# A change to a kernel

A Trainium2 kernel in raw Bass. Each change is traced through the code before it is run; then its result is given, and at the end why.

## The inputs

From the reference program:

~~~python
D_MODEL = 1024
BATCH = 1
SEQ = 1024
DEPTH = 2
DEC_BATCH = 8
DEC_SEQ = 1
PAST_LEN = 1024
PAGE_SIZE = 128
HEAD_DIM = 64
MIX_WIDTH = D_MODEL
N_HEADS_TOTAL = MIX_WIDTH // HEAD_DIM
H_A = N_HEADS_TOTAL // 2
H_B = N_HEADS_TOTAL // 4
H_C = N_HEADS_TOTAL - H_A - H_B
KV_A = max(1, H_A // 4)
GQA_A = H_A // KV_A
W_A = H_A * HEAD_DIM
W_B = H_B * HEAD_DIM
W_C = H_C * HEAD_DIM
KVW_A = KV_A * HEAD_DIM
L_CMP = 32
L_SEL = 64
TOP_N = 8
WINDOW = 512
Q_BLOCK = 128
RET_CHUNK = 128
ROPE_THETA = 10000.0
EPS = 1e-6
ATT_SCALE = HEAD_DIM ** -0.5
RET_KEY_SCALE = HEAD_DIM ** -0.5
FORCE_BONUS = 1e3
FOX_BIAS_CENTER = 2.5
_SPLIT_SIZES = (W_A, KVW_A, KVW_A, KVW_A, KVW_A, KVW_A, KVW_A, 3 * H_A, W_A,
                W_B, W_B, W_B, H_B, W_B,
                W_C, W_C, W_C, W_C)
D_IN = sum(_SPLIT_SIZES)
kernel_name = 'hymba_nsa_fox_retention_step'
f32 = jnp.float32
~~~

The reference program's inputs, by name, type and shape:

~~~text
x_prompt: float32 [1, 1024, 1024]
x_sample: float32 [8, 1, 1024]
cache_nsa_cmp: float32 [2, 80, 128, 2, 2, 64]
cache_nsa_slc: float32 [2, 80, 128, 2, 2, 64]
cache_fox_kv: float32 [2, 80, 128, 2, 4, 64]
cache_fox_logf: float32 [2, 80, 128, 4]
state_nsa_win: float32 [2, 8, 512, 2, 2, 64]
state_ret: float32 [2, 8, 4, 64, 64]
page_table: int32 [8, 8]
norm_w: float32 [2, 1024]
w_in: float32 [2, 1024, 3868]
fox_bf: float32 [2, 4]
nsa_q_norm: float32 [2, 64]
nsa_k_norm: float32 [2, 3, 64]
fox_q_norm: float32 [2, 64]
fox_k_norm: float32 [2, 64]
ret_gn_w: float32 [2, 256]
w_out: float32 [2, 1024, 1024]
~~~

## The kernel

This version passes the check below. Parts that the changes do not touch are left out, as marked.

~~~python
from contextlib import ExitStack
import numpy as np
import concourse.bass as bass
from concourse import mybir
F32 = mybir.dt.float32
F32R = mybir.dt.float32r
BF16 = mybir.dt.bfloat16
I32 = mybir.dt.int32
ALU = mybir.AluOpType
ACT = mybir.ActivationFunctionType
AX = mybir.AxisListType
P = 128
D = 1024
K = D // P
SEQ = 1024
# ... lines 16 to 21 left out
HD = 64
HA, HB, HC = 8, 4, 4
KV = 2
GQ = HA // KV
L_CMP, L_SEL, WINDOW = 32, 64, 512
NCMP = SEQ // L_CMP
NSEL = SEQ // L_SEL
WT = WINDOW // P
EPS = 1e-6
SCALE = HD ** -0.5
BIG = 1e30
MXH = 2 * P
SMALL = 3 * HA + HB
UNITS = []
# ... lines 36 to 40 left out
WMAX = max(u["width"] for u in UNITS)
# ... lines 42 to 46 left out
CONSTS = [("rope", (T, 2, HD)), ("mean", (T, NCMP)), ("keep", (T, NCMP)), ("bias", (T, NCMP)), ("sel_mul", (4, NSEL)),
# ... lines 48 to 53 left out
LOG_G = np.log1p(-np.exp2(-5.0 - np.arange(HC, dtype=np.float32))).astype(np.float32)
# ... lines 55 to 66 left out
    cos, sin = np.cos(ang).astype(f), np.sin(ang).astype(f)
# ... lines 68 to 70 left out
    mean = np.where(pos[:, None] // L_CMP == blk[None, :], f(1.0 / L_CMP), f(0))
# ... lines 72 to 78 left out
    decay = np.where(diff >= 0, np.exp(np.maximum(diff, 0)[None] * LOG_G[:, None, None]), 0).transpose(1, 0, 2)
    xi = np.exp((i + 1)[:, None] * LOG_G[None, :])
    zeta = np.exp((P - 1 - i)[:, None] * LOG_G[None, :])
# ... lines 82 to 89 left out
    st = {"seq_T": eq(np.arange(NB), p // 16), "seq": eq(p // 16, np.arange(NB)), "same": same,
          "suffix": -1.0 * (same & (p[:, None] >= p[None, :])), "own": eq(p % 16, np.arange(16)),
          "win0": BIG * (p[:, None] % 16 == 0), "newm": BIG * (p[:, None] % 16 != 15), "half": p[:, None] % 2,
          "g_ret": np.exp(LOG_G)[p // 4 % HC][:, None], "hown": eq(p // 4 % HC, np.arange(HC)),
          "head_of": eq(r64 % HA, np.arange(HA)), "row_seq": eq(r64 // HA, np.arange(NB)),
          "fhead_of": eq(r32 % HB, np.arange(HB)), "frow_seq": eq(r32 // HB, np.arange(NB)),
# ... lines 96 to 113 left out
def layer_plan():
# ... lines 115 to 138 left out
    for u, unit in enumerate(UNITS):
# ... lines 140 to 154 left out
        for r in range(T + 4):
# ... lines 156 to 163 left out
                                y_out=count.get(f"y_out{tiles % 2}", 0), y=count.get("y_ready", 0) if r == 0 else 0,
# ... lines 165 to 178 left out
            if 1 <= r <= T + 1:
                ys[r - 1] = add("y", u=u, r=r - 1, z=zs[r - 1], up=sig("y_ready"), wait_t=count["pe_t"], wait_o=count.get("pe_o", 0))
# ... lines 181 to 198 left out
    for k in range(K):
        add("w", u=len(UNITS), k=k, n=slices, up=sig("w_split"), wait_z=count["pe_z"], wait_f=0)
# ... lines 201 to 265 left out
        st = add("SC", it=it, z=take("z"), cs=sig("cmp_in"), e=sig("cmp_exp"), p=sig("cmp_p"))
# ... lines 267 to 275 left out
        st = add("T", it=it, kb=x, lanes=lanes, t=take("t"), hi=sig("pt_hi"))
# ... lines 277 to 281 left out
        st = it[("T", x)]
# ... lines 283 to 287 left out
        st = add("OT", it=it, t=take("t"), up=sig("att_done"))
# ... lines 289 to 291 left out
    for src, c, width in (("q", 0, 512), ("new", 512, 512), ("fq", 1024, 256), ("newf", 1280, 512), ("ret", 1792, 512),
                      ("ret", 2304, 256)):
# ... lines 294 to 300 left out
        first, fox = n, br.startswith("fox")
# ... lines 302 to 321 left out
def decoder_step(nc, x_prompt, x_sample, cache_cmp, cache_slc, cache_fox, cache_logf, state_win, state_ret,
# ... lines 323 to 333 left out
    with ExitStack() as ctx:
# ... lines 335 to 340 left out
        S = {name: ctx.enter_context(nc.semaphore(name)) for name in sorted(names)}
        fired = {}
        def hit(ins, name, by=1):
            fired[name] = fired.get(name, 0) + by
            ins.then_inc(S[name], by)
            return fired[name]
# ... lines 347 to 352 left out
        big_hi, at = place(at, "big_hi", [P, K, 1024], F32R)
        big_lo, at = place(at, "big_lo", [P, K, 1024], F32R)
        raw_at = at
        raw, at = place(at, "w_raw", [P, 3, 1024])
        region = at
        Y, at = place(at, "head_rows", [P, 2, 10 * HD])
        sq, at = place(at, "squares", [P, 7 * HD])
# ... lines 360 to 363 left out
        qT, at = place(at, "qT", [P, 4, SEQ], F32R)
        kT, at = place(at, "kT", [P, 4, SEQ], F32R)
        V, at = place(at, "V", [P, T, 2, P], F32R)
        w_at = at
        w_hi, at = place(at, "w_hi_t", [P, K, WMAX], F32R)
        w_lo, at = place(at, "w_lo_t", [P, K, WMAX], F32R)
        w_end = at
        at2 = w_at
        prob, at2 = place(at2, "prob", [P, 2, 4, SEQ])
        pt_hi, at2 = place(at2, "pt_hi_t", [P, 2, 512], F32R)
        pt_lo, at2 = place(at2, "pt_lo_t", [P, 2, 512], F32R)
        oT, at2 = place(at2, "oT", [P, 512])
        at = max(at, at2)
        at2 = region
        fin, at2 = place(at2, "fin", [P, 4, P])
        cmp_s0, at2 = place(at2, "cmp_scores", [P, 4, NCMP])
# ... lines 380 to 383 left out
        lfT, at2 = place(at2, "logf_T", [HB, SEQ])
        cT, at2 = place(at2, "decay_T", [HB, SEQ])
        at2 = unit_at
        x_t, at2 = place(at2, "x_tile", [P, 2, D])
        xn, at2 = place(at2, "xn_tile", [P, 2, D])
        x_sq, at2 = place(at2, "x_squares", [P, D])
        norm_row, at2 = place(at2, "norm_row", [P, D])
        at2 = unit_at
        rk_T, at2 = place(at2, "ret_kT", [P, P])
        rqx_T, at2 = place(at2, "ret_qxT", [P, P])
        rq_z, at2 = place(at2, "ret_q_blocks", [P, 2, P])
        rat, at2 = place(at2, "ret_scores", [P, 2, P])
        rk, at2 = place(at2, "ret_k", [P, 2, P])
        rvz, at2 = place(at2, "ret_v_blocks", [P, 2, 2, P])
        rzv, at2 = place(at2, "ret_zeta_v", [P, 2, P])
        rstate, at2 = place(at2, "ret_state", [P, P])
        ro, at2 = place(at2, "ret_out", [P, 2, P])
        ro_sq, at2 = place(at2, "ret_squares", [P, P])
        rqx, at2 = place(at2, "ret_qx", [P, 2, P])
        ret_mix, at2 = place(at2, "ret_mix", [P, 2, P])
        assert at2 <= w_at
        gated, at2 = place(unit_at, "gated", [P, T, D])
        at2 = region
        ge, at2 = place(at2, "gate_e", [P, 2, 512])
        mixl, at2 = place(at2, "mix_tile", [P, 2, 512])
        gated_s, gates_end = place(at2, "gated_s", [NB, D])
# ... lines 410 to 412 left out
        res, at2 = place(at2, "residual", [P, 2, D])
# ... lines 414 to 456 left out
        C = columns(cst, CONSTS)
# ... lines 458 to 466 left out
        gn_row = keep("gn_row", [P, HC * HD])
        bf_row = keep("bf_row", [P, HB])
        small = keep("small", [P, T + 1, SMALL])
        ag = keep("ag", [P, T + 1, 3 * HA])
# ... lines 471 to 474 left out
        kvm = keep("kv_means", [NCMP, P])
        kbr = keep("k_means_rows", [NCMP, 256])
        vb = keep("vb", [NCMP, P], F32R)
        kbT = keep("kbT", [P, 2, NCMP], F32R)
        tiny = keep("tiny", [P, 208])
        TN = columns(tiny, [("ss", (2, 8)), ("rs", (2, 8)), ("halfneg", (8,)), ("nm", (8,)), ("den", (4, 4)), ("cden", (4,)),
                            ("cnm", (4,)), ("co", (4,)), ("m8", (8,)), ("imp", (NSEL + 1,)), ("rep", (NSEL + 1,)), ("one", (1,)),
                            ("xss", (2,)), ("xrs", (2,)), ("mu", (2, 2)), ("gss", (2, 2)), ("grs", (2, 2)), ("ptmp", (8,))])
# ... lines 483 to 486 left out
        orow, at2 = place(at2, "s_out_rows", [64, 256])
        wrow, at2 = place(at2, "s_out_spread", [64, 512])
        OA, at2 = place(at2, "s_foxa", [32, 256])
        SM = columns(sm, [("nm", (8,)), ("NM", (8,)), ("dn", (8,)), ("rd", (8,)), ("NMA", (4,)), ("denA", (4,)), ("imp", (2,)),
# ... lines 491 to 498 left out
        zS = ctx.enter_context(nc.psum_tensor("z_slots", [P, 2, 2, 512], F32))
        tS = ctx.enter_context(nc.psum_tensor("t_slots", [P, 2, 512], F32))
        oS = ctx.enter_context(nc.psum_tensor("o_slots", [P, 2, 512], F32))
# ... lines 502 to 506 left out
        def heads(t, n=HD):
            return t.rearrange("p (h d) -> p h d", d=n)
        def bc(ap, axis, n):
            s = list(ap.unsqueeze(axis).shape)
            s[axis] = n
            return ap.unsqueeze(axis).to_broadcast(s)
# ... lines 513 to 523 left out
        for st in steps:
# ... lines 525 to 532 left out
        def ssc_of(st):
            H = HB if st.br.startswith("fox") else HA
            return ssc[:].rearrange("p t h -> p (t h)")[:, 0:st.toks * H].rearrange("p (t h) -> p t h", h=H)
        block = ctx.enter_context(nc.Block())
        @block.tensor
        def _(pe):
# ... lines 539 to 543 left out
            def project(st):
# ... lines 545 to 549 left out
                for k in range(K):
                    if r == 0:
                        pe.wait_ge(S["w_split"], st.slices + k + 1)
                    hi, lo = ((big_hi[:, k, r * P:(r + 1) * P], big_lo[:, k, r * P:(r + 1) * P]) if r < T
# ... lines 554 to 557 left out
            with pe.Fori(0, DEPTH) as l:
                for st in steps:
                    kd = st.kind
                    if kd in ("xt", "mt"):
                        r = st.r
                        if kd == "xt":
                            pe.wait_ge(S["xn_ready"], r + 1)
# ... lines 565 to 577 left out
                    elif kd == "out":
# ... lines 579 to 581 left out
                        if r == 0:
                            pe.wait_ge(S["w_split"], st.slices)
                        for k in range(K):
                            hi, lo = (mt_hi[:, r % 2, k, :], mt_lo[:, r % 2, k, :]) if r < T else (xs_hi[:, k, :], xs_lo[:, k, :])
# ... lines 586 to 589 left out
                    elif kd == "tr":
                        r, b = st.r, st.b
                        pe.wait_ge(S["y_ready"], st.y)
                        unit = UNITS[st.u]
                        if st.mean:
                            if r == 0:
                                wait(pe, st.mean.before)
# ... lines 597 to 646 left out
                    elif kd == "S":
# ... lines 648 to 652 left out
                        c0, c1 = it.k0 * P, (t + 1) * P
# ... lines 654 to 676 left out
                    elif kd == "PV":
# ... lines 678 to 684 left out
                        c0 = st.lanes[0] * P
# ... lines 686 to 706 left out
                    elif kd == "s_soft":
                        H = HB if st.br.startswith("fox") else HA
                        pe.wait_ge(S["s_dve"], st.nm)
# ... lines 710 to 725 left out
                    elif kd == "s_v":
                        fox = st.br.startswith("fox")
                        H, w = (HB, 256) if fox else (HA, P)
# ... lines 729 to 761 left out
        def _(act):
            A = act.activation
# ... lines 764 to 769 stand in the diff
                    kd = st.kind
                    if kd == "x":
# ... lines 772 to 777 left out
                    elif kd in ("xt", "mt"):
# ... lines 779 to 781 left out
                        for i, t in enumerate(st.t):
                            act.wait_ge(S["pe_t"], t.up)
                            if r == T:
                                out, n = xs_hi[:], NB
                            else:
# ... lines 787 to 793 stand in the diff
                        if st.k == 0:
                            if st.wait_z:
                                act.wait_ge(S["pe_z"], st.wait_z)
                            if st.wait_f:
# ... lines 798 to 812 stand in the diff
                            act.wait_ge(S["y_ready"], st.tiles - 1)
                        if st.wait_t:
                            act.wait_ge(S["pe_t"], st.wait_t)
                        if st.y_out:
# ... lines 817 to 823 stand in the diff
                            done(A(Y[0:n, b, 0:384], zS[0:n, z.s, 0, 0:384], ACT.Copy), *z.free)
                            w = 256
# ... lines 826 to 832 stand in the diff
                        kind = UNITS[st.u]["kind"]
                        act.wait_ge(S["pe_t"], st.t[0].up)
# ... lines 835 to 871 stand in the diff
                        n = (t + 1 - it.k0) * P
                        slot = (st.p - 1) % 8
                        if it.t_before and st.a == 0:
                            act.wait_ge(S["pe_t"], it.t_before)
                        if it.ot_before and st.a == 0:
                            act.wait_ge(S["att_done"], it.ot_before)
# ... lines 878 to 887 stand in the diff
                        act.wait_ge(S["pe_t"], st.t.up)
# ... lines 889 to 926 stand in the diff
                act.sem_inc(S["ends"], 1)
                act.wait_ge(S["next_layer"], l + 1)
        @block.vector
        def _(dve):
            TT, TS, STT, CP = dve.tensor_tensor, dve.tensor_scalar, dve.scalar_tensor_tensor, dve.tensor_copy
# ... lines 932 to 937 stand in the diff
                done(CP(idx_u[:, :, 0], idx_f[:]), name)
# ... lines 939 to 945 stand in the diff
            def reduce(out, in_, op=ALU.add, name="dve_step", value=None):
                done(dve.tensor_reduce(out=out, in_=in_, op=op, axis=AX.X), name, value)
            done(dve.memset(TN["one"], 1.0), "pro_dve")
            done(dve.memset(TN["halfneg"], -0.5), "pro_dve")
# ... lines 950 to 957 left out
            with dve.Fori(0, DEPTH) as l:
# ... lines 959 to 963 left out
                for st in steps:
                    kd = st.kind
                    if kd == "x":
                        r, n, b = st.r, rows(st.r), st.r % 2
                        if r == 0:
                            dve.wait_ge(S["norm_in"], 16)
# ... lines 970 to 976 stand in the diff
                            dve.wait_ge(S["split_hi"], st.hi[i])
                            if r == T:
                                hi, lo, n = xs_hi[:], xs_lo[:], NB
                            elif kd == "xt":
                                hi, lo = (x[:, 4 * i:4 * i + 4, r * P:(r + 1) * P] for x in (big_hi, big_lo))
                                n = P
                            else:
# ... lines 984 to 998 stand in the diff
                        if unit["kind"] in ("nsa", "fox"):
                            H = 7 if unit["kind"] == "nsa" else 4
# ... lines 1001 to 1007 stand in the diff
                            dve.wait_ge(S["gate_e"], st.e)
                            done(TS(ge[0:n, b, :], ge[0:n, b, :], 1.0, None, ALU.add))
                            done(dve.reciprocal(ge[0:n, b, :], ge[0:n, b, :]))
                            if r < T:
# ... lines 1012 to 1021 stand in the diff
                        cos, sin = (C["rope"][:, r, 0, :], C["rope"][:, r, 1, :]) if r < T else (rope_s[0:n, 0, :], rope_s[0:n, 1, :])
                        if st.u == 0 and r == 0:
                            dve.wait_ge(S["row_w_in"], 64)
                        H = 7 if kind == "nsa" else 4
                        x = heads(Y[0:n, b, 0:H * HD])
                        rt = heads(rot[0:n, 0:H * HD])
                        slots = heads(Y[0:n, b, :])
                        if kind == "ret":
                            wait(dve, z.z.free)
# ... lines 1031 to 1038 stand in the diff
                        else:
                            dve.wait_ge(S["rs"], z.rs)
                            if (kind, i, r) == ("fox", 0, 0):
# ... lines 1042 to 1047 left out
                        if r == T:
                            stored[b] += 16 * y_stores(unit, r)
                            if kind != "ret":
                                w = 256 if kind == "nsa" else P
                                done(TS(Y[0:n, b, 0:w], Y[0:n, b, 0:w], -float(SCALE), None, ALU.mult), "y_ready")
                            continue
                        dve.wait_ge(S["pe_t"], st.wait_t)
                        if kind == "ret":
# ... lines 1056 to 1081 stand in the diff
                        k4 = kbr[:].rearrange("p (t d) -> p t d", d=HD)
                        ks = bc(kvm[:, 0:HD], 1, 2)
                        done(CP(k4[:, 0:2, :].bitcast(F32R), ks))
                        done(TT(k4[:, 2:4, :], ks, k4[:, 0:2, :], ALU.subtract))
                        done(CP(vb[:, 0:HD], kvm[:, HD:P]))
                        done(TT(vb[:, HD:P], kvm[:, HD:P], vb[:, 0:HD].bitcast(F32), ALU.subtract), "kb_split")
                        if st.ag:
                            dve.wait_ge(S["ag_exp"], st.ag)
                            done(TS(ag[:], ag[:], 1.0, None, ALU.add))
                            done(dve.reciprocal(ag[:], ag[:]))
                    elif kd == "logf":
# ... lines 1093 to 1096 left out
                        done(STT(lf[:, 0], lf[:, 0], 0.0, lf[:, 1], ALU.min, ALU.subtract), "lf_ready")
                        wait(dve, st.t[1].free)
                        done(dve.tensor_tensor_scan(cT[:], lfT[:], lfT[:], 0.0, ALU.add, ALU.bypass), "lf_scan")
# ... lines 1100 to 1116 stand in the diff
                        reduce(TN["mu"][:, b, :], x)
# ... lines 1118 to 1124 stand in the diff
                        x = heads(ro[:, b, :])
# ... lines 1126 to 1132 stand in the diff
                    elif kd == "SC":
                        it = st.it
# ... lines 1135 to 1143 left out
                        dve.wait_ge(S["cmp_exp"], st.e)
# ... lines 1145 to 1160 left out
                    elif kd == "S":
# ... lines 1162 to 1165 left out
                        if st.p > 8:
                            dve.wait_ge(S["p_ready"], st.p - 8)
                        dve.wait_ge(S["pe_z"], st.z.up)
                        zf = zS[:, st.z.s].rearrange("p b n -> p (b n)")[:, 0:n]
                        nm = TN["nm"][:, slot:slot + 1]
                        if st.masked:
# ... lines 1172 to 1174 left out
                            if it.br == "slc":
                                out, zf = heads(out), heads(zf)
                                add = bm[:, t, 0:n // HD].unsqueeze(2).to_broadcast([P, n // HD, HD])
                            else:
# ... lines 1179 to 1194 stand in the diff
                        co = TN["co"]
                        if br == "fox":
                            done(dve.reciprocal(co, TN["den"][:, it.den, :]))
# ... lines 1198 to 1200 left out
                        else:
                            gate = ag[:, t, 12 * i:12 * i + 12].rearrange("p (a c) -> p a c", c=3)[:, :, {"cmp": 0, "slc": 1, "win": 2}[br]]
                            if br == "cmp":
                                done(CP(co, gate))
                            else:
# ... lines 1206 to 1225 stand in the diff
                        dve.wait_ge(S["mx_out1"], 16 * T)
                        dve.wait_ge(S["ret_st"], 16 * ret_stores)
# ... lines 1228 to 1251 left out
                    elif kd == "s_k":
# ... lines 1253 to 1256 left out
                        H = HB if fox else HA
# ... lines 1258 to 1261 left out
                        def score(k, t0, n):
# ... lines 1263 to 1267 left out
                            for g in range(KV):
                                q = heads(QR[:, g * 256:(g + 1) * 256])
                                p4 = pr[:, 0:n * 256].rearrange("p (t h d) -> p t h d", h=GQ, d=HD)
# ... lines 1271 to 1276 left out
                    elif kd == "s_soft":
                        fox = st.br.startswith("fox")
                        H = HB if fox else HA
# ... lines 1280 to 1300 left out
                        dve.wait_ge(S["s_act"], st.e)
# ... lines 1302 to 1311 left out
                    elif kd == "s_select":
# ... lines 1313 to 1322 left out
                        for g in range(KV):
                            done(dve.max(SM["m8"][0:NB], s8[:, g, :]))
                            done(dve.match_replace(SM["rep"][0:NB], SM["m8"][0:NB], s8[:, g, :], -2.0))
                            ins = TS(SM["ns"][0:NB, g, :], SM["rep"][0:NB, 0:NSEL], -1.5, None, ALU.is_gt)
# ... lines 1327 to 1335 left out
                    elif kd == "s_v":
                        fox = st.br.startswith("fox")
                        H = HB if fox else HA
# ... lines 1339 to 1347 left out
                    elif kd == "s_o":
# ... lines 1349 to 1363 left out
                        else:
                            fa, fb, nf = SM["fa"], SM["fb"], SM["nf"]
# ... lines 1366 to 1369 left out
                            dve.wait_ge(S["s_foxe"], 2)
# ... lines 1371 to 1387 left out
                    elif kd == "s_ret":
# ... lines 1389 to 1394 left out
                        p4 = heads(pr[:, 0:256])
# ... lines 1396 to 1405 left out
                        mu, ss, rs = (SM[x][0:NB] for x in ("mu", "ss", "rs"))
# ... lines 1407 to 1421 left out
        def _(pool):
            def done(ins, name="pool_step", value=None):
                n = hit(ins, name)
                pool.wait_ge(S[name], value or n)
            def rsqrt_mean(out, ss, n, name, value):
                tmp = TN["ptmp"][0:ss.shape[0], 0:ss.shape[1]]
# ... lines 1428 to 1439 left out
            with pool.Fori(0, DEPTH) as l:
# ... lines 1441 to 1456 left out
                for st in steps:
                    kd = st.kind
                    if kd == "x":
                        r, n, b = st.r, rows(st.r), st.r % 2
                        pool.wait_ge(S["x_sq"], r + 1)
                        if r >= 2:
                            pool.wait_ge(S["xn_ready"], r - 1)
                        rsqrt_mean(TN["xrs"][0:n, b:b + 1], TN["xss"][0:n, b:b + 1], D, "x_rs", r + 1)
                    elif kd == "z" and UNITS[st.u]["kind"] in ("nsa", "fox"):
                        n, H = rows(st.r), 7 if UNITS[st.u]["kind"] == "nsa" else 4
                        pool.wait_ge(S["ss"], st.ss)
                        if st.rs > 2:
                            pool.wait_ge(S["y_ready"], st.rs - 2)
                        rsqrt_mean(TN["rs"][0:n, st.rs % 2, 0:H], TN["ss"][0:n, st.ss % 2, 0:H], HD, "rs", st.rs)
                    elif kd == "ro":
                        b = st.r % 2
                        pool.wait_ge(S["gn_sq"], st.q)
                        if st.gn:
                            pool.wait_ge(S["gn_out"], st.gn)
# ... lines 1476 to 1489 left out
        def _(sp):
# ... lines 1491 to 1506 left out
            with sp.Fori(0, DEPTH) as l:
# ... lines 1508 to 1515 left out
                for st in sp_steps:
                    kd = st.kind
                    if kd == "x":
                        r, b = st.r, st.r % 2
                        if r >= 2:
                            sp.wait_ge(S["xn_ready"], r - 1)
                        src = y_prompt[0, r * P:(r + 1) * P, :] if r < T else y_sample[:, 0, :]
                        hit(sp.dma_start(x_t[0:rows(r), b, :], src), f"x_in{b}", 16)
                    elif kd == "w":
                        n, k = st.n, st.k
                        if n >= 3:
                            sp.wait_ge(S["w_split"], n - 2)
# ... lines 1528 to 1535 left out
                    elif kd == "crow":
                        sp.wait_ge(S["c_out"], 16)
                        sp.wait_ge(S["att_done"], st.wait_f)
# ... lines 1539 to 1571 left out
                    elif kd == "y" and st.r == T:
                        unit, b = UNITS[st.u], st.z.b
                        i = unit["i"]
                        sp.wait_ge(S["y_ready"], st.up)
# ... lines 1576 to 1590 left out
                    elif kd == "y" and st.r < T and UNITS[st.u]["kind"] != "ret":
                        unit, r, b = UNITS[st.u], st.r, st.z.b
                        i = unit["i"]
                        sp.wait_ge(S["y_ready"], st.up)
# ... lines 1595 to 1614 left out
                    elif kd == "gn":
                        i, b, r = UNITS[st.u]["i"], st.r % 2, st.r
                        sp.wait_ge(S["gn_out"], st.up)
# ... lines 1618 to 1625 left out
                    elif kd == "OT" and st.it.br in ("slc", "fox"):
                        it = st.it
                        i, b, t = UNITS[it.u]["i"], it.acc % 2, it.t
                        sp.wait_ge(S["att_done"], st.up)
# ... lines 1630 to 1712 left out
~~~

## The check

Each version is built for the chip and then run in the instruction-level simulator with its race detector on. The run must end, and the outputs must be finite and agree with the reference within bounds. A version can fail by a data race, a semaphore race, a deadlock, NaN or inf, wrong values, a read of memory that it has not written, or a refusal by the build. The simulator fills memory that was never written with NaN and refuses most reads of bytes that still belong to an earlier tile. The race detector takes semaphore waits and drains, with what follows from them, as order. Queue order serves between TensorE's matmuls and transposes, except in the row-tile case below; on another engine it does not order a compute instruction's write after an earlier compute instruction's read, whatever the distance. It also counts as data races, when nothing orders them, two engines on one PSUM bank and 32-partition quadrant, reads included; two matmuls from different row tiles of one tiling mode into one bank and quadrant; and two Pool instructions in which different Q7 cores both read or both write the same 16 partitions, the cores being counted from each operand's start partition. A wait on an engine's compute instruction covers its earlier compute instructions. Most reads of SBUF or PSUM bytes last written under another tensor's name are refused, padding included.

## Change 1, to the kernel above

~~~diff
--- before.py
+++ after.py
@@ -764,6 +764,8 @@
             def done(ins, name="act_step", value=None):
                 n = hit(ins, name)
                 act.wait_ge(S[name], value or n)
+            def send(ins, name="act_step", value=None):
+                hit(ins, name)
             act.wait_ge(S["start"], 2)
             with act.Fori(0, DEPTH) as l:
                 for st in steps:
@@ -787,7 +789,7 @@
                                 out = (big_hi[:, 4 * i:4 * i + 4, r * P:(r + 1) * P] if kd == "xt" else mt_hi[:, r % 2, 4 * i:4 * i + 4, :])
                                 n = P
                             w = out.shape[1] * n
-                            done(A(out, tS[:, t.s, 0:w].rearrange("p (k n) -> p k n", n=n), ACT.Copy), "split_hi")
+                            send(A(out, tS[:, t.s, 0:w].rearrange("p (k n) -> p k n", n=n), ACT.Copy), "split_hi")
                     elif kd == "w":
                         n = st.n
                         act.wait_ge(S[f"w_in{n % 3}"], 16 * (n // 3 + 1))
@@ -798,15 +800,15 @@
                                 act.wait_ge(S["att_done"], st.wait_f)
                         if st.u < len(UNITS):
                             w = UNITS[st.u]["width"]
-                            done(A(w_hi[:, st.k, 0:w], raw[:, n % 3, 0:w], ACT.Copy), "w_hi")
-                        else:
-                            done(A(big_hi[:, st.k, :], raw[:, n % 3, :], ACT.Copy), "w_hi")
+                            send(A(w_hi[:, st.k, 0:w], raw[:, n % 3, 0:w], ACT.Copy), "w_hi")
+                        else:
+                            send(A(big_hi[:, st.k, :], raw[:, n % 3, :], ACT.Copy), "w_hi")
                     elif kd == "z":
                         r, z, unit = st.r, st.z, UNITS[st.u]
                         n = rows(r)
                         act.wait_ge(S["pe_z"], z.up)
                         if unit["kind"] == "gate":
-                            done(A(ge[0:n, z.n % 2, :], zS[0:n, z.s, 0, :], ACT.Exp, scale=-1.0), "gate_e")
+                            send(A(ge[0:n, z.n % 2, :], zS[0:n, z.s, 0, :], ACT.Exp, scale=-1.0), "gate_e")
                             continue
                         b = st.b
                         if st.tiles >= 2:
@@ -817,7 +819,7 @@
                             act.wait_ge(S[f"y_out{b}"], st.y_out)
                         if unit["kind"] == "nsa":
                             if st.u == 0:
-                                done(A(small[0:n, r, :], zS[0:n, z.s, 0, 320:320 + SMALL], ACT.Copy))
+                                send(A(small[0:n, r, :], zS[0:n, z.s, 0, 320:320 + SMALL], ACT.Copy))
                             done(A(Y[0:n, b, :].rearrange("p (s c) -> p s c", s=2), zS[0:n, z.s, :, 0:320], ACT.Copy), *z.free)
                             w = 448
                         else:
@@ -826,7 +828,7 @@
                         if unit["kind"] != "ret":
                             if st.ss >= 2:
                                 act.wait_ge(S["ss"], st.ss - 1)
-                            done(A(sq[0:n, 0:w], Y[0:n, b, 0:w], ACT.Square), "y_in")
+                            send(A(sq[0:n, 0:w], Y[0:n, b, 0:w], ACT.Square), "y_in")
                     elif kd == "tr":
                         r = st.r
                         cs = slice(r * P, (r + 1) * P)
@@ -835,37 +837,37 @@
                         p4 = lambda s, n: tS[:, s, 0:n * P].rearrange("p (a n) -> p a n", n=P)
                         if kind == "ret":
                             s = st.t[0].s
-                            done(A(rq_z[0:64, 0, :], tS[0:64, s, 0:P], ACT.Copy))
-                            done(A(rq_z[64:128, 1, :], tS[64:128, s, 0:P], ACT.Copy))
-                            done(A(rqx_T[:], tS[:, s, P:2 * P], ACT.Copy))
-                            done(A(rk_T[:], tS[:, s, 2 * P:3 * P], ACT.Copy), *st.t[0].free)
+                            send(A(rq_z[0:64, 0, :], tS[0:64, s, 0:P], ACT.Copy))
+                            send(A(rq_z[64:128, 1, :], tS[64:128, s, 0:P], ACT.Copy))
+                            send(A(rqx_T[:], tS[:, s, P:2 * P], ACT.Copy))
+                            send(A(rk_T[:], tS[:, s, 2 * P:3 * P], ACT.Copy), *st.t[0].free)
                         else:
                             m = 4 if kind == "nsa" else 2
-                            done(A(qT[:, 0:m, cs], p4(st.t[0].s, m), ACT.Copy), *st.t[0].free)
+                            send(A(qT[:, 0:m, cs], p4(st.t[0].s, m), ACT.Copy), *st.t[0].free)
                             act.wait_ge(S["pe_t"], st.t[1].up)
-                            done(A(kT[:, :, cs], p4(st.t[1].s, 4), ACT.Copy), *st.t[1].free)
+                            send(A(kT[:, :, cs], p4(st.t[1].s, 4), ACT.Copy), *st.t[1].free)
                     elif kd == "kb":
                         act.wait_ge(S["pe_t"], st.pe)
-                        done(A(kvm[:], oS[0:NCMP, st.mean.s, 0:P], ACT.Copy), *st.mean.free)
+                        send(A(kvm[:], oS[0:NCMP, st.mean.s, 0:P], ACT.Copy), *st.mean.free)
                         if st.ag:
-                            done(A(ag[:], small[:, :, 0:3 * HA], ACT.Exp, scale=-1.0), "ag_exp")
+                            send(A(ag[:], small[:, :, 0:3 * HA], ACT.Exp, scale=-1.0), "ag_exp")
                         act.wait_ge(S["pe_t"], st.t.up)
-                        done(A(kbT[:], tS[:, st.t.s, 0:2 * NCMP].rearrange("p (a n) -> p a n", n=NCMP), ACT.Copy), *st.t.free)
+                        send(A(kbT[:], tS[:, st.t.s, 0:2 * NCMP].rearrange("p (a n) -> p a n", n=NCMP), ACT.Copy), *st.t.free)
                     elif kd == "logf":
                         act.wait_ge(S["lf_abs"], st.a)
                         done(A(lf[:, 1], lf[:, 1], ACT.Exp))
                         done(A(lf[:, 1], lf[:, 1], ACT.Ln, bias=TN["one"]), "lf_ln")
                         for i, t in enumerate(st.t):
                             act.wait_ge(S["pe_t"], t.up)
-                            done(A(lfT[:, i * 512:(i + 1) * 512], tS[0:HB, t.s, :], ACT.Copy), *t.free)
+                            send(A(lfT[:, i * 512:(i + 1) * 512], tS[0:HB, t.s, :], ACT.Copy), *t.free)
                     elif kd == "ro":
                         act.wait_ge(S["pe_o"], st.up)
                         if st.gn:
                             act.wait_ge(S["gn_out"], st.gn)
-                        done(A(ro[:, st.r % 2, :], oS[:, st.o.s, 0:P], ACT.Copy), "ret_copy")
+                        send(A(ro[:, st.r % 2, :], oS[:, st.o.s, 0:P], ACT.Copy), "ret_copy")
                     elif kd == "SC":
                         act.wait_ge(S["cmp_in"], st.cs)
-                        done(A(cmp_s0[:], cmp_s0[:], ACT.Exp, scale=-1.0), "cmp_exp")
+                        send(A(cmp_s0[:], cmp_s0[:], ACT.Exp, scale=-1.0), "cmp_exp")
                     elif kd == "S":
                         it = st.it
                         a, t = it.lanes[st.a]
@@ -878,10 +880,10 @@
                         kw = dict(bias=TN["nm"][:, slot:slot + 1], scale=-1.0, accum_out=TN["den"][:, it.den, st.a:st.a + 1])
                         if st.masked:
                             wait(act, st.z.free)
-                            done(A(prob[:, it.buf, st.a, 0:n], prob[:, it.buf, st.a, 0:n], ACT.Exp, **kw), "p_ready")
+                            send(A(prob[:, it.buf, st.a, 0:n], prob[:, it.buf, st.a, 0:n], ACT.Exp, **kw), "p_ready")
                         else:
                             act.wait_ge(S["nm_ready"], st.nm)
-                            done(A(prob[:, it.buf, st.a, 0:n], zS[:, st.z.s].rearrange("p b n -> p (b n)")[:, 0:n], ACT.Exp, **kw), "p_ready")
+                            send(A(prob[:, it.buf, st.a, 0:n], zS[:, st.z.s].rearrange("p b n -> p (b n)")[:, 0:n], ACT.Exp, **kw), "p_ready")
                     elif kd == "T":
                         it = st.it
                         n = NCMP if it.br == "cmp" else P
@@ -889,38 +891,34 @@
                         if st.hi > 2:
                             act.wait_ge(S["pv_done"], st.hi - 2)
                         c0 = st.lanes[0] * P
-                        done(A(pt_hi[0:n, st.hi % 2, c0:512], tS[0:n, st.t.s, c0:512], ACT.Copy), "pt_hi")
+                        send(A(pt_hi[0:n, st.hi % 2, c0:512], tS[0:n, st.t.s, c0:512], ACT.Copy), "pt_hi")
                     elif kd == "OE":
                         it = st.it
                         act.wait_ge(S["pv_done"], st.pv)
                         if st.ot:
                             act.wait_ge(S["pe_t"], st.ot)
-                        done(A(oT[:], oS[:, it.o.s, :], ACT.Copy), *it.o.free)
+                        send(A(oT[:], oS[:, it.o.s, :], ACT.Copy), *it.o.free)
                     elif kd == "s_begin":
                         act.wait_ge(S["s_begin"], 1)
                     elif kd == "s_rep":
                         dst = {"q": QR[:], "new": NK[:].rearrange("p a c -> p (a c)"), "fq": FQ[:], "newf": NF[:],
                                "ret": RR[:].rearrange("p a c -> p (a c)")}[st.dst][:, st.off:st.off + st.width]
                         act.wait_ge(S["pe_z"], st.z.up)
-                        done(A(dst, zS[:, st.z.s, 0, 0:st.width], ACT.Copy), *st.z.free)
+                        send(A(dst, zS[:, st.z.s, 0, 0:st.width], ACT.Copy), *st.z.free)
                     elif kd == "s_soft":
                         H = HB if st.br.startswith("fox") else HA
                         act.wait_ge(S["s_dve"], st.e_in)
-                        done(A(ssc_of(st), ssc_of(st), ACT.Exp, scale=-1.0), "s_act")
+                        send(A(ssc_of(st), ssc_of(st), ACT.Exp, scale=-1.0), "s_act")
                     elif kd == "s_keep":
                         act.wait_ge(S["sv_done"], sv_before[id(st)])
-                        done(A(OA[:], oS[0:32, st.o.s, 0:256], ACT.Copy), *st.o.free)
+                        send(A(OA[:], oS[0:32, st.o.s, 0:256], ACT.Copy), *st.o.free)
                     elif kd == "s_o":
                         fox = st.br.startswith("fox")
                         n, w = (32, 256) if fox else (64, P)
                         act.wait_ge(S["sv_done"], sv_before[id(st)])
                         if prev_so[id(st)]:
                             act.wait_ge(S["s_dve"], prev_so[id(st)])
-                        done(A(orow[0:n, 0:w], oS[0:n, st.o.s, 0:w], ACT.Copy), *st.o.free)
-                        if fox:
-                            act.wait_ge(S["s_fox"], 1)
-                            done(A(SM["fa"], SM["fa"], ACT.Exp, scale=-1.0), "s_foxe")
-                            done(A(SM["fb"], SM["fb"], ACT.Exp, scale=-1.0), "s_foxe")
+                        send(A(orow[0:n, 0:w], oS[0:n, st.o.s, 0:w], ACT.Copy), *st.o.free)
                     elif kd == "s_ret":
                         act.wait_ge(S["s_dve"], st.end)
                         act.wait_ge(S["s_end"], 1)
@@ -932,6 +930,8 @@
             def done(ins, name="dve_step", value=None):
                 n = hit(ins, name)
                 dve.wait_ge(S[name], value or n)
+            def send(ins, name="dve_step", value=None):
+                hit(ins, name)
             def indices(name):
                 done(TT(idx_f[:], base_f[:].to_broadcast([P, 13]), SC["idx_mul"], ALU.mult), name)
                 done(TT(idx_f[:], idx_f[:], SC["idx_add"], ALU.add), name)
@@ -939,7 +939,7 @@
             def rope(x, tmp, cos, sin, n):
                 H = x.shape[1]
                 h2 = HD // 2
-                done(TT(tmp[:, :, 0:h2], x[:, :, h2:HD], bc(sin[:, 0:h2], 1, H), ALU.mult))
+                send(TT(tmp[:, :, 0:h2], x[:, :, h2:HD], bc(sin[:, 0:h2], 1, H), ALU.mult))
                 done(TT(tmp[:, :, h2:HD], x[:, :, 0:h2], bc(sin[:, h2:HD], 1, H), ALU.mult))
                 done(TT(x, x, bc(cos, 1, H), ALU.mult))
                 done(TT(x, x, tmp, ALU.add))
@@ -970,7 +970,7 @@
                         dve.wait_ge(S["x_rs"], r + 1)
                         if st.pe:
                             dve.wait_ge(S["pe_t"], st.pe)
-                        done(STT(xn[0:n, b, :], x_t[0:n, b, :], TN["xrs"][0:n, b:b + 1], norm_row[0:n, :], ALU.mult, ALU.mult), "xn_ready")
+                        send(STT(xn[0:n, b, :], x_t[0:n, b, :], TN["xrs"][0:n, b:b + 1], norm_row[0:n, :], ALU.mult, ALU.mult), "xn_ready")
                     elif kd in ("xt", "mt"):
                         r = st.r
                         for i, t in enumerate(st.t):
@@ -984,15 +984,15 @@
                                 hi, lo = (x[:, r % 2, 4 * i:4 * i + 4, :] for x in (mt_hi, mt_lo))
                                 n = P
                             w = hi.shape[1] * n
-                            done(TT(lo, tS[:, t.s, 0:w].rearrange("p (k n) -> p k n", n=n), hi.bitcast(F32), ALU.subtract), *t.free)
+                            send(TT(lo, tS[:, t.s, 0:w].rearrange("p (k n) -> p k n", n=n), hi.bitcast(F32), ALU.subtract), *t.free)
                     elif kd == "w":
                         n, k = st.n, st.k
                         dve.wait_ge(S["w_hi"], n + 1)
                         if st.u < len(UNITS):
                             w = UNITS[st.u]["width"]
-                            done(TT(w_lo[:, k, 0:w], raw[:, n % 3, 0:w], w_hi[:, k, 0:w].bitcast(F32), ALU.subtract), "w_split")
-                        else:
-                            done(TT(big_lo[:, k, :], raw[:, n % 3, :], big_hi[:, k, :].bitcast(F32), ALU.subtract), "w_split")
+                            send(TT(w_lo[:, k, 0:w], raw[:, n % 3, 0:w], w_hi[:, k, 0:w].bitcast(F32), ALU.subtract), "w_split")
+                        else:
+                            send(TT(big_lo[:, k, :], raw[:, n % 3, :], big_hi[:, k, :].bitcast(F32), ALU.subtract), "w_split")
                     elif kd == "z":
                         r, z, unit = st.r, st.z, UNITS[st.u]
                         n = rows(r)
@@ -1001,7 +1001,7 @@
                             dve.wait_ge(S["y_in"], st.ysq)
                             if st.rs > 2:
                                 dve.wait_ge(S["rs"], st.rs - 2)
-                            reduce(TN["ss"][0:n, st.ss % 2, 0:H], heads(sq[0:n, 0:H * HD]), name="ss")
+                            send(dve.tensor_reduce(out=TN["ss"][0:n, st.ss % 2, 0:H], in_=heads(sq[0:n, 0:H * HD]), op=ALU.add, axis=AX.X), "ss")
                         elif unit["kind"] == "gate":
                             half, b = unit["i"], z.n % 2
                             cs = slice(half * 512, (half + 1) * 512)
@@ -1012,10 +1012,10 @@
                                 g = half * T + r
                                 dve.wait_ge(S[f"mix_in{g % 2}"], 16 * (g // 2 + 1))
                                 done(TT(ge[:, b, :], ge[:, b, :], mixl[:, g % 2, :], ALU.mult))
-                                done(TT(gated[:, r, cs], ge[:, b, :], zS[:, z.s, 0, :], ALU.mult), *z.free)
+                                send(TT(gated[:, r, cs], ge[:, b, :], zS[:, z.s, 0, :], ALU.mult), *z.free)
                             else:
                                 done(TT(ge[0:n, b, :], ge[0:n, b, :], mixs[:, cs], ALU.mult))
-                                done(TT(gated_s[:, cs], ge[0:n, b, :], zS[0:n, z.s, 0, :], ALU.mult), *z.free)
+                                send(TT(gated_s[:, cs], ge[0:n, b, :], zS[0:n, z.s, 0, :], ALU.mult), *z.free)
                     elif kd == "y":
                         r, z, unit = st.r, st.z, UNITS[st.u]
                         n, b, kind, i = rows(r), z.b, unit["kind"], unit["i"]
@@ -1031,8 +1031,8 @@
                             if r == 0:
                                 if ret_stores:
                                     dve.wait_ge(S["ret_st"], 16 * ret_stores)
-                                done(dve.memset(rstate[:], 0.0))
-                                done(dve.memset(rq_z[:], 0.0))
+                                send(dve.memset(rstate[:], 0.0))
+                                send(dve.memset(rq_z[:], 0.0))
                                 done(dve.memset(rvz[:], 0.0))
                             rope(x, rt, cos, sin, n)
                             done(TS(Y[0:n, b, 128:256], Y[0:n, b, 128:256], float(SCALE), None, ALU.mult), *(("y_ready",) if r == T else ()))
@@ -1056,26 +1056,26 @@
                             if st.wait_o:
                                 dve.wait_ge(S["pe_o"], st.wait_o)
                             stored_v = slots[:, 4:6, :]
-                            done(CP(rk[:, b, :], Y[:, b, 128:256]))
-                            done(TT(heads(rqx[:, b, :]), slots[:, 0:2, :], C["xi"][:, 2 * i:2 * i + 2].unsqueeze(2).to_broadcast([P, 2, HD]), ALU.mult))
+                            send(CP(rk[:, b, :], Y[:, b, 128:256]))
+                            send(TT(heads(rqx[:, b, :]), slots[:, 0:2, :], C["xi"][:, 2 * i:2 * i + 2].unsqueeze(2).to_broadcast([P, 2, HD]), ALU.mult))
                             for h in range(2):
-                                done(CP(rvz[:, b, h, h * HD:(h + 1) * HD], stored_v[:, h, :]))
-                            done(TT(heads(rzv[:, b, :]), stored_v, C["zeta"][:, 2 * i:2 * i + 2].unsqueeze(2).to_broadcast([P, 2, HD]), ALU.mult), "y_ready")
+                                send(CP(rvz[:, b, h, h * HD:(h + 1) * HD], stored_v[:, h, :]))
+                            send(TT(heads(rzv[:, b, :]), stored_v, C["zeta"][:, 2 * i:2 * i + 2].unsqueeze(2).to_broadcast([P, 2, HD]), ALU.mult), "y_ready")
                             continue
                         m = 4 if kind == "nsa" else 2
                         sp = split[:, b, :]
                         q2 = sp[:, 0:2 * m * HD].rearrange("p (m t d) -> p m t d", t=2, d=HD)
                         qs = slots[:, 0:m, :]
-                        done(TS(q2[:, :, 0, :].bitcast(F32R), qs, -float(SCALE), None, ALU.mult))
-                        done(STT(q2[:, :, 1, :], qs, -float(SCALE), q2[:, :, 0, :], ALU.mult, ALU.subtract))
                         k4 = sp[:, 512:1024].rearrange("p (m t d) -> p m t d", t=4, d=HD)
                         ks = slots[:, 4:6, :] if kind == "nsa" else slots[:, 2:4, :]
                         ks2 = bc(ks, 2, 2)
-                        done(CP(k4[:, :, 0:2, :].bitcast(F32R), ks2))
-                        done(TT(k4[:, :, 2:4, :], ks2, k4[:, :, 0:2, :], ALU.subtract))
                         vs = slots[:, 8:10, :] if kind == "nsa" else slots[:, 4:6, :]
+                        send(TS(q2[:, :, 0, :].bitcast(F32R), qs, -float(SCALE), None, ALU.mult))
+                        send(CP(k4[:, :, 0:2, :].bitcast(F32R), ks2))
                         done(CP(V[:, r, :, 0:HD], vs))
-                        done(TT(V[:, r, :, HD:P], vs, V[:, r, :, 0:HD].bitcast(F32), ALU.subtract), "y_ready")
+                        send(STT(q2[:, :, 1, :], qs, -float(SCALE), q2[:, :, 0, :], ALU.mult, ALU.subtract))
+                        send(TT(k4[:, :, 2:4, :], ks2, k4[:, :, 0:2, :], ALU.subtract))
+                        send(TT(V[:, r, :, HD:P], vs, V[:, r, :, 0:HD].bitcast(F32), ALU.subtract), "y_ready")
                         stored[b] += 16 * y_stores(unit, r)
                     elif kd == "kb":
                         wait(dve, st.mean.free)
@@ -1100,17 +1100,14 @@
                     elif kd == "ra":
                         i = UNITS[st.u]["i"]
                         dve.wait_ge(S["pe_o"], st.up)
-                        done(TT(rat[:], oS[:, st.o.s, 0:256].rearrange("p (h n) -> p h n", h=2), C["decay"][:, 2 * i:2 * i + 2, :], ALU.mult), *st.o.free)
+                        send(TT(rat[:], oS[:, st.o.s, 0:256].rearrange("p (h n) -> p h n", h=2), C["decay"][:, 2 * i:2 * i + 2, :], ALU.mult), *st.o.free)
                     elif kd == "ro":
                         i, b = UNITS[st.u]["i"], st.r % 2
                         dve.wait_ge(S["ret_copy"], st.c)
                         for h in range(2):
                             hs = slice(h * HD, (h + 1) * HD)
                             ins = STT(rstate[hs, hs], rstate[hs, hs], G_CHUNK[2 * i + h], oS[hs, st.o.s, P + h * HD:P + (h + 1) * HD], ALU.mult, ALU.add)
-                            if h:
-                                done(ins, *st.o.free)
-                            else:
-                                done(ins)
+                            send(ins, *(st.o.free if h else ()))
                         x = heads(ro[:, b, :])
                         if st.rs > 2:
                             dve.wait_ge(S["gn_rs"], st.rs - 2)
@@ -1118,7 +1115,7 @@
                         done(TS(TN["mu"][:, b, :], TN["mu"][:, b, :], 1.0 / HD, None, ALU.mult))
                         done(TT(x, x, TN["mu"][:, b, :].unsqueeze(2).to_broadcast([P, 2, HD]), ALU.subtract))
                         done(TT(ro_sq[:], ro[:, b, :], ro[:, b, :], ALU.mult))
-                        reduce(TN["gss"][:, b, :], heads(ro_sq[:]), name="gn_sq")
+                        send(dve.tensor_reduce(out=TN["gss"][:, b, :], in_=heads(ro_sq[:]), op=ALU.add, axis=AX.X), "gn_sq")
                     elif kd == "gn":
                         i, b = UNITS[st.u]["i"], st.r % 2
                         dve.wait_ge(S["gn_rs"], st.rs)
@@ -1126,7 +1123,7 @@
                         done(TT(x, x, TN["grs"][:, b, :].unsqueeze(2).to_broadcast([P, 2, HD]), ALU.mult))
                         if gn_n >= 2:
                             dve.wait_ge(S[f"mx_out{b}"], 16 * (gn_n // 2))
-                        done(TT(ret_mix[:, b, :], ro[:, b, :], gn_row[:, i * P:(i + 1) * P], ALU.mult), "gn_out")
+                        send(TT(ret_mix[:, b, :], ro[:, b, :], gn_row[:, i * P:(i + 1) * P], ALU.mult), "gn_out")
                         gn_n += 1
                     elif kd == "ret_state":
                         ret_stores += 2
@@ -1179,16 +1176,16 @@
                                 if it.h == 0 and it.i == 0 and st.a == 0:
                                     dve.wait_ge(S["c_in"], 16 * (UNITS[it.u]["i"] + 1))
                                 add = crow[:, it.h, 0:n]
-                            done(dve.tensor_tensor_reduce(out=out, in0=zf, in1=add, scale=1.0, scalar=3e38, op0=ALU.add, op1=ALU.min,
+                            send(dve.tensor_tensor_reduce(out=out, in0=zf, in1=add, scale=1.0, scalar=3e38, op0=ALU.add, op1=ALU.min,
                                                           accum_out=nm), *st.z.free)
                         else:
-                            reduce(nm, zf, ALU.min, "nm_ready")
+                            send(dve.tensor_reduce(out=nm, in_=zf, op=ALU.min, axis=AX.X), "nm_ready")
                     elif kd == "T":
                         it = st.it
                         n = NCMP if it.br == "cmp" else P
                         dve.wait_ge(S["pt_hi"], st.hi)
                         c0 = st.lanes[0] * P
-                        done(TT(pt_lo[0:n, st.hi % 2, c0:512], tS[0:n, st.t.s, c0:512], pt_hi[0:n, st.hi % 2, c0:512].bitcast(F32), ALU.subtract), *st.t.free)
+                        send(TT(pt_lo[0:n, st.hi % 2, c0:512], tS[0:n, st.t.s, c0:512], pt_hi[0:n, st.hi % 2, c0:512].bitcast(F32), ALU.subtract), *st.t.free)
                     elif kd == "OT":
                         it = st.it
                         t, i, br, b = it.t, UNITS[it.u]["i"], it.br, it.acc % 2
@@ -1206,20 +1203,22 @@
                                 done(dve.reciprocal(co, TN["den"][:, it.den, :]))
                                 done(TT(co, co, gate, ALU.mult))
                         dve.wait_ge(S["pe_t"], st.t.up)
+                        if st.up > 1:
+                            dve.wait_ge(S["att_done"], st.up - 1)
                         done(TT(fin[:], tS[:, st.t.s, :].rearrange("p (a d) -> p a d", a=4), co.unsqueeze(2).to_broadcast([P, 4, P]), ALU.mult), *st.t.free)
                         av = heads(acc[:, b, :])
                         if br in ("cmp", "fox"):
                             if it.acc >= 2:
                                 dve.wait_ge(S[f"mix_out{b}"], 16 * (it.acc // 2))
-                            done(TT(av, fin[:, :, 0:HD], fin[:, :, HD:P], ALU.add), "att_done")
+                            send(TT(av, fin[:, :, 0:HD], fin[:, :, HD:P], ALU.add), "att_done")
                         else:
                             done(TT(fin[:, :, 0:HD], fin[:, :, 0:HD], fin[:, :, HD:P], ALU.add))
-                            done(TT(av, av, fin[:, :, 0:HD], ALU.add), "att_done")
+                            send(TT(av, av, fin[:, :, 0:HD], ALU.add), "att_done")
                     elif kd == "out":
                         r, n, z = st.r, rows(st.r), st.z
                         dve.wait_ge(S[f"res_in{r % 2}"], 16 * (r // 2 + 1))
                         dve.wait_ge(S["pe_z"], z.up)
-                        done(TT(res[0:n, r % 2, :], zS[0:n, z.s].rearrange("p b n -> p (b n)"), res[0:n, r % 2, :], ALU.add), *z.free)
+                        send(TT(res[0:n, r % 2, :], zS[0:n, z.s].rearrange("p b n -> p (b n)"), res[0:n, r % 2, :], ALU.add), *z.free)
                     elif kd == "s_begin":
                         dve.wait_ge(S["pe_o"], st.pe_o)
                         dve.wait_ge(S["mx_out0"], 16 * T)
~~~

### Trace

1. Hunks in order.
- ACT gets `send`, which increments without waiting.
- ACT sends replace `done` on: `split_hi` (big_hi/mt_hi/xs_hi from tS), `w_hi`, `gate_e` (ge), `small`, `sq`, rq_z/rqx_T/rk_T, qT/kT, kvm/ag/kbT, lfT, ro, cmp_s0, prob, pt_hi, oT, the replicated sample rows, ssc, OA and orow.
- In ACT `s_o`, four lines go: `if fox:`, the wait on `s_fox`, and two Exp instructions on `SM["fa"]` and `SM["fb"]` that increment `s_foxe`.
- DVE gets `send`. It is used on the first rope product, xn, the lo splits, w_lo/big_lo, `ss`, gated, the rstate/rq_z memsets, the ret operands, the q/k/V splits (reordered), rat, rstate updates, gss, ret_mix, nm/prob, pt_lo, the final acc add and res.
- DVE `OT` gains `if st.up > 1: dve.wait_ge(S["att_done"], st.up - 1)`.

2. ACT splits and weights. Does PE refill a tS slot while ACT still reads it? DVE waits `split_hi` at `st.hi[i]` and then increments `t.free`, so the free follows ACT's read. For weights, DVE waits `w_hi` at n+1 and SP waits `w_split` at n-2 before refilling raw slot n%3: for n=3 it waits 1, the split of n=0. That covers both readers of slot 0.

3. ACT `z`. `small` is sent, then Y is written with a kept `done`, whose wait covers `small`. Thus `sq` reads finished Y, and the later ag Exp reads finished `small`. For the sq rewrite, `act.wait_ge(S["ss"], st.ss - 1)` follows DVE's reduce, which itself waited `y_in`. On gates, ge slot z.n%2 is rewritten after `pe_z`. By the slot protocol, PE reuses z only after `z.free`, which gated (the last ge reader) now fires as it completes.

4. ACT `tr` for ret sends four copies, and only rk_T carries `t[0].free`. Can a waiter see rk_T done and rq_z not? The check says a wait on an engine's compute instruction covers its earlier compute instructions, and ScalarE is strict FIFO in the Trainium skill's "TensorE: Matmul & The Clock Gate". The `logf` case has two lfT copies, and DVE waits `st.t[1].free` before the scan, so both halves are covered. The Exp followed by Ln on `lf[:, 1]` keeps `done`.

5. ACT attention. The masked prob Exp waits `z.free` from DVE's reduce, and the unmasked one waits `nm_ready`. The nm slot (p-1)%8 is rewritten after `p_ready` at p-8: at p=9 it waits 1, the reader of slot 0. The pt_hi slot waits `pv_done` at hi-2, and DVE's pt_lo waits `pt_hi`, inheriting that. The oT rewrite waits `pe_t` at `st.ot`.

6. DVE rope. The lower tmp half is sent, then the upper half is `done` on the same `dve_step`, with n counting both. `TT(x, x, cos)` overwrites x only after that wait, so both reads are finished.

7. DVE `y`. For ret, rvz's memset keeps `done` and covers the two sent memsets. The rk/rqx/rvz/rzv writes are disjoint, and the last carries `y_ready`. For nsa/fox, q hi and k hi are sent, V hi is `done`, and only then are the three lo parts computed. Each reads a hi part already covered. `ks`, `ks2` and `vs` are all defined before use in the new order. The reordered writes touch separate ranges of split and V.

8. DVE ret. The two rstate updates use disjoint partitions 0-63 and 64-127. Does the next chunk's update read an unfinished rstate? The waited `reduce(TN["mu"]...)` comes between and covers them. ro_sq is read by the sent gss reduce. On the next trip, waited mu steps stand before ro_sq is rewritten. ret_mix goes out on `gn_out`, and ACT's ro rewrite waits `gn_out`.

9. DVE `OT`. The last add reads fin and writes acc without waiting. The next fin write could race that read; at up=2 the new line waits 1, at up=3 it waits 2, which closes fin and the read-after-write on acc. co is last read by the fin product, which keeps `done`. At up=1 there is no earlier add in the layer.

10. `x`. The sent xn of r reads xrs slot r%2; Pool waits `xn_ready` at r-1 before rewriting it. At r=2 that is 1, the reader of slot 0. Unit buffers overlay x_t later, but DVE has waited `split_hi`, which follows ACT, `pe_t` and PE's wait `pe.wait_ge(S["xn_ready"], r + 1)`.

11. The removed `s_o` block. The waits and increments that go with it are ACT's wait for `s_fox` 1, two increments of `s_foxe`, by 1 each through `hit`, and ACT's own waits on `s_foxe` in `done`. Who needs them? In DVE's `s_o` fox branch, `fa, fb, nf` are taken and then `dve.wait_ge(S["s_foxe"], 2)` stands. No diff hunk reaches that line; DVE's last hunk ends at `s_begin`.

12. Does something else raise `s_foxe`? Among printed lines, only the two removed ACT instructions name it as an increment. The diff adds no replacement on ACT, DVE or Pool. The passing version supplied exactly 2 for the wait of 2. Some DVE lines around it are left out, but no hunk changes them, so no new increment hides there. The semaphore stays at 0 and the wait needs 2.

13. Consequence in the first layer: DVE reaches the fox `s_o` step and stops. ACT passes on to `s_ret`, where `act.wait_ge(S["s_dve"], st.end)` depends on DVE's later steps. The layer cannot end, since the queues after it wait on DVE.

14. Among the remaining sends, OA and orow carry their `o.free`; ssc carries `s_act`, which DVE waits; rat and res carry `free`. The left-out consumers are unchanged and waited on the same signals before.

15. Weighing: the relaxed waits checked are closed by semaphore chains or later waited instructions. The missing `s_foxe` increments are certain on every schedule, and no earlier race emerged. The forecast is a hang at DVE's wait for `s_foxe` 2 in the first layer's sample part.

Verdict before the run: it deadlocks (chance of passing: 2 in 100).

### Result

The version deadlocked.

~~~text
DeadlockException: Deadlock detected!
simulate(): machine quiescent with 13 timeline(s) still parked — deadlock:
  The program has branches, so an instruction said to be still to come may never run.
  Core 0: DVE is stuck at I-13207 (TensorTensor, kernel.py:1370): s_foxe (Sem173) is 0 and must be >= 2. Nothing found on this core adds to it.
  Core 0: PE is stuck at I-6193 (EventSemaphore, just before kernel.py:749): s_dve (Sem170) is 26 and must be >= 27. DVE I-12800 (TensorScalarPtr, kernel.py:1235) adds 1 on each pass of its loop, and DVE is stuck in that loop at I-13207; 31 more instructions would add to it.
  Core 0: ACT is stuck at I-9258 (EventSemaphore, just before kernel.py:803): s_dve (Sem170) is 26 and must be >= 32. D
~~~

## Trying a fix

Steps 11 to 13 found this fault: the message's `s_foxe` at 0, needed 2, is DVE's wait, starved by the two removed ACT Exp instructions. PE at `s_dve` 26 of 27 and ACT at 26 of 32 are parked behind DVE. The printed message is cut there.

~~~diff
--- before.py
+++ after.py
@@ -920,4 +920,8 @@
                             act.wait_ge(S["s_dve"], prev_so[id(st)])
                         send(A(orow[0:n, 0:w], oS[0:n, st.o.s, 0:w], ACT.Copy), *st.o.free)
+                        if fox:
+                            act.wait_ge(S["s_fox"], 1)
+                            done(A(SM["fa"], SM["fa"], ACT.Exp, scale=-1.0), "s_foxe")
+                            done(A(SM["fb"], SM["fb"], ACT.Exp, scale=-1.0), "s_foxe")
                     elif kd == "s_ret":
                         act.wait_ge(S["s_dve"], st.end)
~~~

The block again waits for `s_fox` 1, computes both exponentials and raises `s_foxe` to the 2 that DVE needs, as the passing version did. The `orow` copy stays a `send` with its `st.o.free` increment. The patch adds no new count. The risk is a race among the relaxed waits that the deadlock hid, in the sample tail or the second layer; the trace's chains make that less likely than a pass. Chance of passing: 86 in 100.

The patched version passed the check.

The run confirms that restoring the block ends the deadlock and that the relaxed waits pass with it; the patched version was not run on a chip. The patch cures the fault, because both exponentials are computed again and each raises `s_foxe` by 1. It gives up only the deletion in `s_o`. Both Exp instructions keep `done`, and no run tested `send` there, nor any hunk alone. No other printed place shows the slip.

## Why change 1 failed

A wait for at least a count needs increments that reach it. The rule comes from the code and the deadlock report. Before the change, the two ACT Exp instructions gave 1 + 1 = 2 through `hit`, and ACT's wait for `s_fox` 1 stood before them. A chip would hang too, since no instruction raises the semaphore; the Trainium skill's "Debugging Trainium Hangs" names unsatisfiable semaphore waits as a cause.

The trace in hindsight. The forecast was right, for the right cause. Steps 11 and 12 decided it, and both hold. Step 13 placed ACT's block at its `s_dve` wait in `s_ret`; the message gives the semaphore and not that step, so the exact place is likely only. Step 12 rested partly on left-out DVE lines, and the message settles it with "Nothing found on this core adds to it". The pass of the patched version, which keeps all the relaxed waits, settles for the simulator the doubts closed in steps 2 to 10 and 14. Step 14 leaned on left-out consumers.

To carry over. When a change deletes instructions, list every semaphore those instructions increment, and check that the increments that remain still reach the count of each surviving wait, here `s_foxe` at 2 on another engine.
